# A change to a kernel

A Trainium2 kernel in Tile. Each change is traced through the code before it is run; then its result is given, and at the end why.

## The inputs

From the reference program:

~~~python
D_MODEL = 2048
BATCH = 1
SEQ = 256
DEPTH = 1
CTX_LEN = 256
GRID_W = 64
HEAD_DIM = D_MODEL // 16
N_HEADS_A = 8
N_KV_A = 2
GQA_GROUP = N_HEADS_A // N_KV_A
WINDOW = 128
BLOCK = 128
N_HEADS_B = 8
NB_ROWS = 8
NB_COLS = 16
D_FF = ((8 * D_MODEL // 3 + 255) // 256) * 256
CONV_W = 3
ROPE_BASE = 10000.0
EPS = 1e-6
NEG_INF = -1e30
W_QA = N_HEADS_A * HEAD_DIM
W_KA = N_KV_A * HEAD_DIM
W_B = N_HEADS_B * HEAD_DIM
SPLIT_WIDTHS = (W_QA, W_KA, W_KA, W_B, W_B, W_B, D_MODEL, D_MODEL)
SPLIT_POINTS = tuple(sum(SPLIT_WIDTHS[:i + 1]) for i in range(len(SPLIT_WIDTHS) - 1))
D_IN = sum(SPLIT_WIDTHS)
kernel_name = 'hybrid_dit_window_gqa_natten_convffn'
_drawn_inputs = setup_inputs
def setup_inputs(seed: int = 0) -> dict:
    key = jax.random.key(seed)
    ks = jax.random.split(key, 20)
    def nrm(k, shape, scale):
        return jax.random.normal(k, shape, jnp.float32) * scale
    def gain(k):
        return 1.0 + nrm(k, (DEPTH, D_MODEL), 0.05)
    return {
        'x': nrm(ks[0], (BATCH, SEQ, D_MODEL), 1.0),
        'c': nrm(ks[1], (BATCH, D_MODEL), 1.0),
        'ctx': nrm(ks[2], (BATCH, CTX_LEN, D_MODEL), 1.0),
        'c_ctx': nrm(ks[3], (D_MODEL,), 1.0),
        'w_mod': nrm(ks[4], (DEPTH, D_MODEL, 6 * D_MODEL), D_MODEL ** -0.5),
        'b_mod': nrm(ks[5], (DEPTH, 6 * D_MODEL), 0.01),
        'g_attn_pre': gain(ks[6]),
        'g_attn_post': gain(ks[7]),
        'g_ffn_pre': gain(ks[8]),
        'g_ffn_post': gain(ks[9]),
        'w_in': nrm(ks[10], (DEPTH, D_MODEL, D_IN), D_MODEL ** -0.5),
        'sink_a': nrm(ks[11], (DEPTH, N_HEADS_A), 1.0),
        'rpb_b': nrm(ks[12], (DEPTH, N_HEADS_B, 2 * NB_ROWS - 1, 2 * NB_COLS - 1), 0.5),
        'w_br_a': nrm(ks[13], (DEPTH, W_QA, D_MODEL), W_QA ** -0.5),
        'w_br_b': nrm(ks[14], (DEPTH, W_B, D_MODEL), W_B ** -0.5),
        'w_o': nrm(ks[15], (DEPTH, D_MODEL, D_MODEL), D_MODEL ** -0.5),
        'w_up': nrm(ks[16], (DEPTH, D_MODEL, 2 * D_FF), D_MODEL ** -0.5),
        'conv_w': nrm(ks[17], (DEPTH, CONV_W, 2 * D_FF), CONV_W ** -0.5),
        'conv_b': nrm(ks[18], (DEPTH, 2 * D_FF), 0.01),
        'w_down': nrm(ks[19], (DEPTH, D_FF, D_MODEL), D_FF ** -0.5),
    }
def setup_inputs(seed=0):
    import zlib
    import numpy as np
    out = dict(_drawn_inputs(seed))
    spreads = {}
    factors = {'b_mod': 2.933, 'sink_a': 8.0, 'conv_b': 8.0}
    for name, (base, spread) in spreads.items():
        noise = np.random.default_rng([zlib.crc32(name.encode()), seed]).standard_normal(out[name].shape)
        drawn = base * np.exp(spread * noise) if base else spread * noise
        out[name] = jnp.asarray(drawn.astype(out[name].dtype))
    for name, factor in factors.items():
        out[name] = (out[name] * factor).astype(out[name].dtype)
    return out
~~~

## The kernel

This version passes the check below. Parts that the changes do not touch are left out, as marked.

~~~python
from contextlib import ExitStack
import numpy as np
import concourse.bass as bass
import concourse.tile as tile
from concourse import mybir
from concourse._compat import with_exitstack
from concourse.masks import make_identity
F32 = mybir.dt.float32
F32R = mybir.dt.float32r
AF = mybir.ActivationFunctionType
ALU = mybir.AluOpType
P = 128
D = 2048
KT = D // P
S = 256
L = 256
T2 = S + L
HD = 128
NHA, NKVA, NHB = 8, 2, 8
GRP = NHA // NKVA
DFF = 5632
FT = DFF // P
NMOD = 96
EPS = 1e-6
NEG = -1e30
SCALE = HD ** -0.5
C_BMOD = 0
# ... lines 28 to 31 left out
C_CW = 160
C_CB = C_CW + 3 * 2 * FT
C_SINK = C_CB + 2 * FT
NCOL = C_SINK + NHA
B_V = 0
B_Q = 10
B_BR = B_Q + 16
B_WO = B_BR + 48
B_UP = B_WO + 16
B_DN = B_UP + 88
NBLK = B_DN + 44
NK1 = 6
NK2 = NKVA + NHB - NK1
ND = 4
SW = (KT - ND) * P // 4
KW = (NKVA + NHB) * P
@with_exitstack
def layer_kernel(ctx, tc, xc, xt, ccol, crow, wm_sc, wm_sd, wm_sh, wm_b, cols, wk, wkt, ws, rope, mask_a, bias_b, out):
    nc = tc.nc
    sync = nc.sync
    cp = ctx.enter_context(tc.tile_pool(name="cp", bufs=1))
    wp = ctx.enter_context(tc.tile_pool(name="wp", bufs=2))
    up = ctx.enter_context(tc.tile_pool(name="up", bufs=2))
    ps = ctx.enter_context(tc.tile_pool(name="ps", bufs=1, space=bass.MemoryType.PSUM))
    def acc(name):
        return ps.tile([P, 512], F32, tag="a", bufs=6, name=name)
    def bank(name):
        return ps.tile([P, 512], F32, tag="b", bufs=2, name=name)
    col = cp.tile([P, NCOL], F32, name="col")
    cc = cp.tile([P, KT, 32], F32, name="cc")
    ident = cp.tile([P, P], F32, name="ident")
    modx = cp.tile([P, 64], F32, name="modx")
    gcol = cp.tile([P, 2, KT], F32, name="gcol")
    bgc = cp.tile([P, KT], F32, name="bgc")
    eps = cp.tile([P, 1], F32, name="eps")
    nc.gpsimd.memset(cc, 0.0)
    nc.gpsimd.memset(eps, EPS)
    make_identity(nc, ident)
    sel = cp.tile([P, 2], F32, name="sel")
    nc.vector.tensor_reduce(
        out=sel[:], in_=ident[:].rearrange("p (j w) -> p w j", j=4)[:, 0:2, :], axis=mybir.AxisListType.X, op=ALU.add)
    c2 = col[:, C_CW : C_CW + 2 * KT].rearrange("p (k v) -> p k v", v=2)
    cp.tile([P, 80], F32, name="rim")
    nc.scalar.dma_start(out=c2, in_=ccol)
    nc.scalar.activation(cc[:, :, 0:2], c2, AF.Silu)
    x1d = tc.dram_tile([P, 2, D], F32, name="x1d")
    sild = tc.dram_tile([2 * KT, P], F32, name="sild")
    ggd = tc.dram_tile([2, KT, P], F32, name="ggd")
# ... lines 80 to 82 left out
    def raw_block(src, shape=(P, 2048), parts=1):
        nraw[0] += 1
        r = wp.tile([P, 2048], F32, tag="raw", bufs=4, name=f"raw{nraw[0]}")
        n = int(np.prod(shape[1:]))
        v = r[:, :n]
        for q in range(0, n, n // parts):
            w = slice(q, q + n // parts) if parts > 1 else slice(None)
            sync.dma_start(out=v[:, w] if len(shape) == 2 else v.rearrange("p (a b) -> p a b", a=shape[1]), in_=src[:, w] if parts > 1 else src)
        return v
    def split(hi, lo, src, after=None):
        with ExitStack() as es:
            if after:
                es.enter_context(tc.issue_after(after[0]))
            a_ = nc.scalar.activation(hi, src, AF.Copy)
        with ExitStack() as es:
            if after:
                es.enter_context(tc.issue_after(after[1]))
            v_ = nc.vector.tensor_tensor(out=lo, in0=src, in1=hi, op=ALU.subtract)
        return a_.ins, v_.ins
    def halves(r, off, pool=None, after=None):
        n = r.shape[-1]
        b = 1 if pool else 2
        h, lo = (
            (pool or wp).tile([P, 2048 + 128], F32R, tag=f"w{q}", bufs=b, name=f"w{q}{nraw[0]}")[:, off : off + 2048]
            for q in "hl")
        for q in (slice(0, n // 2), slice(n // 2, n)):
            last[:] = split(h[:, q], lo[:, q], r[:, q], after)
        return h, lo
    srcs = [(wk[k, :, : NK1 * P], (P, NK1 * P)) for k in range(2)]
    srcs += [(wk[2 * g : 2 * g + 2, :, : NK1 * P].rearrange("k p n -> p k n"), (P, 2, NK1 * P)) for g in range(1, 8)]
    b0 = len(srcs)
    srcs += [(ws[i], (P, 2048)) for i in range(NBLK)]
    raws, parts, nblk, place, queue, last = {}, {q: None for q in range(b0)}, [b0], {}, {}, []
    def load_to(i):
        for q in range(min(i, len(srcs) - 1) + 1):
            if q not in raws:
                raws[q] = raw_block(*srcs[q])
    def split_to(i):
        load_to(i)
        for q in range(min(i, len(srcs) - 1) + 1):
            if q not in parts:
                parts[q] = halves(raws[q], 8 if q - b0 < B_Q else 0, place.get(q), queue.get(q))
    def block(ahead=2, split=True):
        i = nblk[0]
        nblk[0] += 1
        split_to(i + 1 if split else i)
        load_to(i + ahead)
        return parts[i]
    def mm2(pt, wh, wl, act, k0, n, kk0, first, last, step=P, off=0):
        for i in range(n):
            a = act[:, kk0 + i]
            w = slice((k0 + i) * step + off, (k0 + i) * step + off + P)
            nc.tensor.matmul(pt[:, :], wh[:, w], a, start=first and i == 0, stop=False, skip_group_check=True)
            nc.tensor.matmul(pt[:, :S], wl[:, w], a[:, 0], start=False, stop=last and i == n - 1, skip_group_check=True)
    def add_halves(out_, pt, nm):
        t = up.tile([P, S], F32, tag="half", bufs=2, name=f"half_{nm}")
        a_ = nc.scalar.activation(t[:], pt[:, S:], AF.Copy)
        v_ = nc.vector.tensor_tensor(out=out_, in0=pt[:, :S], in1=t[:], op=ALU.add)
        return a_.ins, v_.ins
    def rstd_of(pt, dst):
        nc.scalar.activation(dst, pt, AF.Sqrt, scale=1.0 / D, bias=eps[:, 0:1])
        nc.vector.reciprocal(dst, dst)
    held, mod_end = [], [48]
    def load_mod():
        if nmod[0] + len(held) < mod_end[0]:
            held.append(raw_block(wm_b[nmod[0] + len(held)]))
    def mods(n, row, ahead=1):
        for _ in range(min(n, mod_end[0] - nmod[0])):
            if not held:
                load_mod()
            r = held.pop(0)
            j = nmod[0]
            nmod[0] += 1
            if ahead:
                load_mod()
            nc.vector.scalar_tensor_tensor(
                out=r, in0=r, scalar=1.0, in1=row, op0=ALU.mult, op1=ALU.mult, accum_out=modx[:, j : j + 1])
    def silu_row(pool, tag="crb", bufs=1, v=0, like=F32):
        r = pool.tile([P, D + (0 if like == F32 else 128)], like, tag=tag, bufs=bufs, name=f"crb{v}_{nmod[0]}")
        r = r if like == F32 else r[:, :D].bitcast(F32)
        sync.dma_start(out=r, in_=sild[v * KT : v * KT + KT].rearrange("a b -> (a b)").partition_broadcast(P))
        return r
    def warm_sqrt(src, nm):
        t = up.tile([P, 1], F32, tag="warm", bufs=1, name=f"warm_{nm}")
        nc.scalar.activation(t[:], src, AF.Sqrt)
    def gain_cols(i, j0, g0, pool):
        g = pool.tile([P, 120], F32, tag="gr", bufs=1, name=f"gr{i}")[:, :KT]
        nc.vector.tensor_tensor(
            out=g, in0=modx[:, j0 : j0 + KT], in1=col[:, C_BMOD + 32 + j0 : C_BMOD + 32 + j0 + KT], op=ALU.add)
        nc.vector.tensor_tensor(out=g, in0=g, in1=col[:, g0 : g0 + KT], op=ALU.mult)
        return g
    def gain_dram(i, g):
        pt = bank(f"ptg{i}")
        nc.tensor.transpose(pt[:KT, :P], g, ident[:])
        e = up.tile([P, P], F32, tag="half", bufs=2, name=f"ge{i}")
        nc.scalar.activation(e[:KT, :], pt[:KT, :P], AF.Copy)
        sync.dma_start(out=ggd[i], in_=e[:KT, :])
    def gain_row(i, dst):
        sync.dma_start(out=dst, in_=ggd[i].rearrange("a b -> (a b)").partition_broadcast(P))
    def keep_busy(n, nm):
        pt = bank(f"busy_{nm}")
        for _ in range(n):
            nc.tensor.matmul(pt[:, :P], ident[:], ident[:], start=True, stop=True)
    zs = ExitStack()
    with ExitStack() as mx:
        hp = mx.enter_context(tc.tile_pool(name="hp", bufs=1))
        hx = hp.tile([P, KT, 2, S], F32R, name="hx")
        with ExitStack() as at:
            ap = at.enter_context(tc.tile_pool(name="ap", bufs=1, side="right"))
            kT = ap.tile([P, NKVA + NHB, T2], F32, name="kT")
            ones = kT[:, 0, :P]
            nc.gpsimd.memset(ones, 1.0)
            def rope_of(t, which, nm):
                tr = up.tile([P, S], F32, tag="half", bufs=2, name=f"tr_{nm}")
                for a, b in ((0, 64), (64, 0)):
                    nc.scalar.activation(tr[a : a + 64, :], t[b : b + 64, :], AF.Copy)
                nc.vector.tensor_tensor(out=t, in0=t, in1=rp[:, 2 * which], op=ALU.mult)
                nc.vector.tensor_tensor(out=tr[:], in0=tr[:], in1=rp[:, 2 * which + 1], op=ALU.mult)
                nc.vector.tensor_tensor(out=t, in0=t, in1=tr[:], op=ALU.add)
            kv = at.enter_context(ExitStack())
            hcp = kv.enter_context(tc.tile_pool(name="hcp", bufs=1))
            hc = hcp.tile([P, KT, 2, L], F32R, name="hc")
            shc = hcp.tile([P, 2, KT], F32, name="shc")
            hh = (hx, hc)
            st = kv.enter_context(ExitStack())
            sp = st.enter_context(tc.tile_pool(name="sp", bufs=1, side="right"))
            xn = sp.tile([P, KT, T2], F32, name="xn")
            ssq = sp.tile([P, T2], F32, tag="ssq", bufs=1, name="ssq")
            Gc = sp.tile([P, KT, 2], F32, name="Gc")
            sh0 = sp.tile([P, ND, 2], F32, name="sh0")
            rsc = {}
            def load_sc(k):
                if k < KT:
                    rsc[k] = raw_block(wm_sc[k], parts=1 if k else 2)
            def load_xn(k, n=2):
                if k < KT:
                    sync.dma_start(out=xn[:, k : k + n], in_=xc[:, k : k + n])
            load_sc(0)
            load_to(0)
            load_xn(0, 1)
            sync.dma_start(out=col[:, :C_CW], in_=cols[:, :C_CW])
            load_sc(1)
            load_xn(1, 1)
            load_to(1)
            nc.vector.scalar_tensor_tensor(
                out=bgc[:], in0=col[:, C_BMOD + KT : C_BMOD + 2 * KT], scalar=1.0,
                in1=col[:, C_GPRE1 : C_GPRE1 + KT], op0=ALU.add, op1=ALU.mult)
            def narrow(k, n):
                pm = bank(f"pm{k}")
                for t in range(n):
                    for q in range(KT):
                        j = q % 4
                        nc.tensor.matmul(
                            pm[32 * j : 32 * j + 32, t * P : t * P + P], cc[:, q, :], rsc[k + t][:, q * P : q * P + P],
                            start=q < 4, stop=q >= KT - 4, skip_group_check=True)
                return pm
            def evacuated(k, n, pm):
                ev = up.tile([P, 2 * P], F32, tag="half", bufs=2, name=f"ev{k}")
                e_ = nc.scalar.activation(ev[:, : n * P], pm[:, : n * P], AF.Copy)
                if k == 0:
                    queue[0] = (e_.ins, e_.ins)
                return ev
            def scale_of(k, n, ev):
                pt = bank(f"ptm{k}")
                for t in range(n):
                    nc.tensor.matmul(pt[:, 2 * t : 2 * t + 2], ev[:, t * P : t * P + P], sel[:], start=True, stop=True)
                for t in range(n):
                    nc.vector.tensor_scalar(
                        out=Gc[:, k + t, :], in0=pt[:, 2 * t : 2 * t + 2], scalar1=col[:, C_GPRE1 + k + t : C_GPRE1 + k + t + 1],
                        scalar2=bgc[:, k + t : k + t + 1], op0=ALU.mult, op1=ALU.add)
                for t in range(k, k + n):
                    for v in range(2):
                        h_, x_, g_ = hh[v][:, t], xn[:, t, v * S : v * S + S], Gc[:, t, v : v + 1]
                        a_ = nc.scalar.activation(h_[:, 0], x_, AF.Copy, scale=g_)
                        v_ = nc.vector.scalar_tensor_tensor(
                            out=h_[:, 1], in0=x_, scalar=g_, in1=h_[:, 0], op0=ALU.mult, op1=ALU.subtract)
                return a_.ins, v_.ins
            def squares(k, after):
                sq = sp.tile([P, 2, T2], F32, tag="sq", bufs=2, name=f"sq{k}")
                with tc.issue_after(after):
                    nc.scalar.activation(sq[:], xn[:, k : k + 2], AF.Square)
                if k:
                    nc.vector.tensor_tensor(out=sq[:, 0], in0=sq[:, 0], in1=sq[:, 1], op=ALU.add)
                    nc.vector.tensor_tensor(out=ssq[:], in0=ssq[:], in1=sq[:, 0], op=ALU.add)
                else:
                    nc.vector.tensor_tensor(out=ssq[:], in0=sq[:, 0], in1=sq[:, 1], op=ALU.add)
            ru = {}
            def load_unit(u):
                if u < KT + KT // 2:
                    ru[u] = sp.tile([P, 2, T2], F32, tag="sq", bufs=2, name=f"ru{u}").rearrange("p a b -> p (a b)")
                    k = 2 * (u - KT)
                    sync.dma_start(
                        out=ru[u].rearrange("p (a b) -> p a b", a=2),
                        in_=wk[k : k + 2, :, NK1 * P :].rearrange("k p n -> p k n"))
            def unit(u):
                if u < KT:
                    n, raw = NK1 * P, raws[u if u < 2 else 1 + u // 2]
                    o = u % 2 * n if u > 1 else 0
                else:
                    n, raw, o = 2 * NK2 * P, ru.pop(u), 0
                h = wp.tile([P, 2048 + 128], F32R, tag="wh", bufs=2, name=f"ku{u}")
                step = 2 * P if u == 0 else n
                for q in range(0, n, step):
                    split(h[:, q : q + step], h[:, n + q : n + q + step], raw[:, o + q : o + q + step], queue.get(u))
                return h[:, :n], h[:, n : 2 * n]
            shrow, rsd, ndot = [], {}, [0]
            junk = kT[:, NK1:].rearrange("p a b -> p (a b)")
            def load_sd(t):
                if t < ND:
                    rsd[t] = sp.tile([P, D], F32, tag="sd", bufs=1, name=f"sd{t}")
                    sync.dma_start(out=rsd[t], in_=wm_sd[t])
            def dot(after=None):
                t, v = divmod(ndot[0], 2)
                ndot[0] += 1
                with ExitStack() as es:
                    if after:
                        es.enter_context(tc.issue_after(after))
                    nc.vector.scalar_tensor_tensor(
                        out=rsd[t][:] if v else junk, in0=rsd[t][:], scalar=1.0, in1=shrow[v], op0=ALU.mult, op1=ALU.mult,
                        accum_out=sh0[:, t, v : v + 1])
                if v:
                    nc.vector.tensor_scalar(
                        out=shc[:, :, t], in0=sh0[:, t], scalar1=col[:, C_BMOD + t : C_BMOD + t + 1], scalar2=None, op0=ALU.add)
                    load_sd(t + 1)
            def keys(pk, wh, wl, o, k):
                w = slice(o, o + P)
                for a, wt in ((0, wh), (1, wh), (0, wl)):
                    for v in range(2):
                        nc.tensor.matmul(
                            pk[:, v * S : v * S + S], wt[:, w], hh[v][:, k, a],
                            start=k == 0 and a == 0 and wt is wh and v == 0, stop=k == KT - 1 and wt is wl,
                            skip_group_check=True)
            order = st.enter_context(ExitStack())
# ... lines 316 to 323 left out
            for k in range(KT):
# ... lines 325 to 334 left out
                if k == 2:
                    cr = sp.tile([P, D], F32, tag="sd", bufs=1, name="cr")[: 2 * KT, :P]
# ... lines 337 to 351 left out
                for i in range(NK1):
# ... lines 353 to 368 left out
                    if k == KT - 2 and i == 3:
                        pss = bank("pss")
                        nc.tensor.matmul(pss[:], ones, ssq[:], start=True, stop=True)
                        rs = sp.tile([P, T2], F32, tag="ssq", bufs=1, name="rs")
# ... lines 373 to 375 left out
            def whole(k):
                for v in range(2):
                    h_, x_, s_ = hh[v][:, k], xn[:, k, v * S : v * S + S], shc[:, v, k : k + 1]
                    nc.scalar.activation(h_[:, 0], x_, AF.Identity, bias=s_)
                    nc.vector.scalar_tensor_tensor(
                        out=h_[:, 1], in0=x_, scalar=s_, in1=h_[:, 0], op0=ALU.add, op1=ALU.subtract)
# ... lines 382 to 384 left out
            for k in range(KT):
# ... lines 386 to 411 left out
                for i in range(k % 4 == 1, NK2):
                    keys(pk[i], *units[KT + k // 2], (k % 2) * NK2 * P + i * P, k)
                    if k == KT - 2 and i < 2:
# ... lines 415 to 417 left out
                        ev = up.tile([P, 2 * P], F32, tag="half", bufs=2, name=f"evsh{i}")
# ... lines 419 to 429 left out
                    if k == KT - 1 and i == 2:
                        pt = bank("ptsd")
                        nc.tensor.transpose(pt[: 2 * KT, :P], shc[:].rearrange("p a b -> p (a b)"), ident[:])
                        ev = up.tile([P, 2 * P], F32, tag="half", bufs=2, name="evsd")
# ... lines 434 to 442 left out
            vp = at.enter_context(tc.tile_pool(name="vp", bufs=1, side="right"))
            vv = vp.tile([P, 4, 1280], F32, name="vv")
            cbp = kv.enter_context(tc.tile_pool(name="cbp", bufs=1))
            rp = vp.tile([P, 4, S], F32, name="rp")
            sync.dma_start(out=rp, in_=rope)
            shr = []
            for v in range(2):
                shr.append(cbp.tile([P, D], F32, tag="row", bufs=2, name=f"shr{v}"))
                sync.dma_start(out=shr[v], in_=shd[v].partition_broadcast(P))
            junk = cbp.tile([P, D], F32, name="junk")
            kb = cbp.tile([P, NKVA + NHB, 2], F32, name="kb")
# ... lines 454 to 456 left out
            def key_bias(i):
                for v in range(2):
                    o_ = slice(v * S, v * S + S)
                    nc.scalar.activation(kT[:, i, o_], kT[:, i, o_], AF.Identity, bias=kb[:, i, v : v + 1])
# ... lines 461 to 499 left out
            bzp = at.enter_context(tc.tile_pool(name="bzp", bufs=1, side="right"))
            bz = bzp.tile([P, 7, S], F32, name="bz")
            sync.dma_start(out=bz[:, 0:2], in_=mask_a)
            nc.gpsimd.memset(bz[:, 6], 0.0)
            gq = mx.enter_context(tc.tile_pool(name="gq", bufs=2))
            sgs, gpool = {}, [gq]
            op = mx.enter_context(tc.tile_pool(name="op", bufs=1))
            ob = op.tile([P, 2 * NHA, S], F32, name="ob")
            at2 = at.enter_context(tc.tile_pool(name="at2", bufs=2, side="right"))
            def gate_done(j, i):
                def f(pg):
                    g = gpool[j > 1].tile([P, S], F32, tag=f"g{i}", bufs=3 if j > 1 else 2, name=f"g{j}_{i}")
                    add_halves(g[:], pg, f"g{j}_{i}")
                    sgs[j, i] = g
                return f
            qs, ra = {}, {}
            def q_split(hd, t):
                qs[hd] = at2.tile([P, 2, S], F32R, tag="q", bufs=3, name=f"q{hd}")
                split(qs[hd][:, 0], qs[hd][:, 1], t)
            def q_rope(hd):
                if hd < NHA:
                    t = ra.pop(hd)
                    rope_of(t[:], 0, f"q{hd}")
                    q_split(hd, t[:])
            def q_done(hd):
                def f(pq):
                    qt_ = at2.tile([P, S], F32, tag="rq", bufs=1, name=f"rq{hd}")
                    if hd < NHA:
                        ra[hd] = qt_
                        add_halves(qt_[:], pq, f"q{hd}")
                    else:
                        t = up.tile([P, S], F32, tag="half", name=f"qb{hd}")
                        nc.scalar.activation(t[:], pq[:, S:], AF.Copy, scale=SCALE)
                        nc.vector.scalar_tensor_tensor(
                            out=qt_[:], in0=pq[:, :S], scalar=SCALE, in1=t[:], op0=ALU.mult, op1=ALU.add)
                        q_split(hd, qt_[:])
# ... lines 536 to 538 left out
            def fill(half):
                if half == 0:
                    n = len(todo)
                    if not n:
                        return
                    cur[:] = [block(2), acc(f"pq{n}"), todo.pop(0)]
                if cur:
                    (wh, wl), pq, done = cur
                    mm2(pq, wh, wl, hx, 8 * half, 8, 8 * half, half == 0, half == 1)
                    if half == 1:
                        done(pq)
                        cur.clear()
            pTs, sms, ks, vs = {}, {}, {}, {}
            def keys_of(hd):
                i = NHB + hd // GRP if hd < NHA else hd - NHA
                if i not in ks:
                    ks[i] = [at2.tile([P, T2], F32R, tag=f"k{q}", bufs=1, name=f"k{q}_{i}") for q in range(2)]
                    split(ks[i][0][:], ks[i][1][:], kT[:, i])
                return ks[i]
            def vals_of(hd):
                i = hd // GRP if hd < NHA else 2 + hd - NHA
                if i not in vs:
                    vs[i] = [at2.tile([P, 4, P], F32R, tag=f"v{q}", bufs=1, name=f"v{q}_{i}") for q in range(2)]
                    split(vs[i][0][:], vs[i][1][:], vv[:, :, i * P : i * P + P])
                return vs[i]
            def scores(hd):
# ... lines 565 to 569 left out
                st_ = at2.tile([P, 2, 4], F32, tag="st", bufs=3, name=f"st{hd}")
                for qt in range(2):
# ... lines 572 to 575 left out
                    sm = sms[hd, qt] = at2.tile([P, T2], F32, tag="sm", bufs=4, name=f"sm{hd}_{qt}")
# ... lines 577 to 586 left out
                    nc.vector.reciprocal(z, z)
                    nc.vector.tensor_scalar(out=sm[:], in0=sm[:], scalar1=z, scalar2=None, op0=ALU.mult)
            def transposes(hd):
                pT = pTs[hd] = at2.tile([P, 4, 2, S], F32R, tag="pT", bufs=1, name=f"pT{hd}")
                for qt in range(2):
                    pt = bank(f"pt{hd}_{qt}")
                    for b in range(4):
                        nc.tensor.transpose(pt[:, b * P : b * P + P], sms[hd, qt][:, b * P : b * P + P], ident[:])
                    cs = slice(qt * P, qt * P + P)
                    split(pT[:, :, 0, cs], pT[:, :, 1, cs], pt[:].rearrange("p (b q) -> p b q", b=4))
            def values(hd):
                vh, vl = vals_of(hd)
                po = acc(f"po{hd}")
                for b in range(4):
                    for q, (v_, a) in enumerate(((vh, 0), (vh, 1), (vl, 0))):
                        nc.tensor.matmul(
                            po[:, :S], v_[:, b], pTs[hd][:, b, a], start=b == 0 and q == 0, stop=b == 3 and q == 2)
                nc.scalar.activation(ob[:, hd], po[:, :S], AF.Copy)
            NH = NHA + NHB
            fill(0)
# ... lines 607 to 628 left out
        zp = zs.enter_context(tc.tile_pool(name="zp", bufs=1, side="right"))
        zz = zp.tile([P, KT, 2, S], F32R, name="zz")
        br = zs.enter_context(ExitStack())
        gp = br.enter_context(tc.tile_pool(name="gp", bufs=2, side="right"))
        gpool.append(gp)
        crb = silu_row(gp)
        oab = gp.tile([P, 2 * NHA, 2, S], F32R, bufs=1, name="oab")
        def gate(j, i):
            wh, wl = block()
            pg = acc(f"pg{j}_{i}")
            mm2(pg, wh, wl, hx, 0, KT, 0, True, True)
            mods(1 if (j, i) not in ((1, 1), (2, 0)) else 0, crb[:])
            gate_done(j, i)(pg)
            nc.scalar.activation(sgs[j, i][:], sgs[j, i][:], AF.Sigmoid)
        for j in range(KT):
# ... lines 644 to 661 left out
            for i in range(2):
                pb = acc(f"pb{j}_{i}")
                mm2(pb, wh, wl, oab, i * 8, 8, i * 8, True, True)
                t = gp.tile([P, S], F32, tag="bt", name=f"bt{j}_{i}")
                add_halves(t[:], pb, f"b{j}_{i}")
                nc.vector.tensor_tensor(out=sg[i][:], in0=sg[i][:], in1=t[:], op=ALU.mult)
            nc.vector.tensor_tensor(out=sg[0][:], in0=sg[0][:], in1=sg[1][:], op=ALU.add)
            split(zz[:, j, 0], zz[:, j, 1], sg[0][:])
        br.close()
    def norm_gain(act, nk, yg, grow, ss, nm, lead, done, extra=None):
        for c in range(4):
            py = [acc(f"py_{nm}{c}_{t}") for t in range(2)]
            cs = slice(c * 512, c * 512 + 512)
            def part(wts, g, t):
                wh, wl = wts
                for kk in range(4):
                    k = 4 * g + kk
                    w = slice(kk * 512, kk * 512 + 512)
                    for q, (a, wt) in enumerate(((0, wh), (1, wh), (0, wl))):
                        nc.tensor.matmul(
                            py[t][:], act[:, k, a, t * P : t * P + P], wt[:, w],
                            start=k == 0 and q == 0, stop=k == nk - 1 and q == 2)
            def close(t, after=None):
                with ExitStack() as es:
                    if after:
                        es.enter_context(tc.issue_after(after))
                    nc.scalar.activation(yg[:, t, cs], py[t][:], AF.Square, accum_out=ss[:, t, c : c + 1])
                nc.vector.tensor_tensor(out=yg[:, t, cs], in0=py[t][:], in1=grow[:, cs], op=ALU.mult)
            n = nk // 4
            for g in range(n if c < 3 else n - lead):
                wts = block(3)
                for t in range(2):
                    part(wts, g, t)
                if extra:
                    extra(c, g)
            if c < 3:
                for t in range(2):
                    close(t)
                if c == 1:
                    warm_sqrt(ss[:, 0, 0:1], nm)
            else:
                wts, after = [], None
                for g in range(n - lead, n):
                    wts.append(block(3))
                    part(wts[-1], g, 0)
                for t in range(2):
                    if t:
                        for i, g in enumerate(range(n - lead, n)):
                            part(wts[i], g, 1)
                    close(t, after)
                    after = done(t)
    def rstd_tok(ss, r):
        nc.vector.tensor_reduce(out=r, in_=ss[:, :3], axis=mybir.AxisListType.X, op=ALU.add)
        nc.vector.tensor_scalar(out=r, in0=r, scalar1=1.0 / D, scalar2=EPS, op0=ALU.mult, op1=ALU.add)
        nc.scalar.activation(r, ss[:, 3:4], AF.Sqrt, scale=1.0 / D, bias=r)
        nc.vector.reciprocal(r, r)
    hs = ctx.enter_context(ExitStack())
    h2p = hs.enter_context(tc.tile_pool(name="h2p", bufs=1))
    h2 = h2p.tile([P, KT, 2, S], F32R, name="h2")
    with ExitStack() as ys:
        yp = ys.enter_context(tc.tile_pool(name="yp", bufs=1))
        x1 = yp.tile([P, 2, D], F32, name="x1")
        def beside(c, g):
            if g == 2 and c in (1, 2):
                sync.dma_start(out=x1[:, c - 1], in_=xt[:, c - 1])
            if c < 3 and g:
                mods(1, crb[:], (c, g) != (2, 3))
            if (c, g) == (2, 3):
                nc.vector.tensor_tensor(
                    out=modx[:, 16:48], in0=modx[:, 16:48], in1=col[:, C_BMOD + 48 : C_BMOD + 80], op=ALU.add)
                nc.vector.scalar_tensor_tensor(
                    out=gcol[:, 1, :], in0=modx[:, 32:48], scalar=1.0, in1=col[:, C_GPRE2 : C_GPRE2 + KT],
                    op0=ALU.add, op1=ALU.mult)
        yg = yp.tile([P, 2, D], F32, name="yg")
        grow = yp.tile([P, D], F32, name="grow")
        ss = yp.tile([P, 2, 2, 4], F32, name="ss")
        r = yp.tile([P, 2, 52], F32, name="r")
        crb = silu_row(yp)
        gain_row(0, grow)
        place[b0 + B_UP - 1] = yp
        def residual(t):
            rstd_tok(ss[:, 0, t], r[:, 0, t : t + 1])
            for c in range(4):
                cs = slice(c * 512, c * 512 + 512)
                v_ = nc.vector.scalar_tensor_tensor(
                    out=x1[:, t, cs], in0=yg[:, t, cs], scalar=r[:, 0, t : t + 1], in1=x1[:, t, cs],
                    op0=ALU.mult, op1=ALU.add)
                a_ = nc.scalar.activation(yg[:, t, cs], x1[:, t, cs], AF.Square, accum_out=ss[:, 1, t, c : c + 1])
            if t == 0:
                rstd_tok(ss[:, 1, t], r[:, 1, t : t + 1])
                return a_.ins
            else:
                v_ = v_.ins
                for c in range(3):
                    with tc.issue_after(v_):
                        v_ = scaled(0, c)
                with tc.issue_after(v_):
                    rstd_tok(ss[:, 1, t], r[:, 1, t : t + 1])
                scaled(1, 0)
                a_ = scaled(1, 1)
                scaled(1, 2)
                with tc.issue_after(a_):
                    a_ = scaled(0, 3)
                with tc.issue_after(a_):
                    scaled(1, 3)
                for q in range(2):
                    sync.dma_start(out=x1d[:, q], in_=x1[:, q])
        def scaled(t, c):
            cs = slice(c * 512, c * 512 + 512)
            if c == 3 or (t, c) == (1, 1):
                return nc.scalar.activation(yg[:, t, cs], x1[:, t, cs], AF.Copy, scale=r[:, 1, t : t + 1]).ins
            return nc.vector.tensor_scalar(
                out=yg[:, t, cs], in0=x1[:, t, cs], scalar1=r[:, 1, t : t + 1], scalar2=None, op0=ALU.mult).ins
        norm_gain(zz, KT, yg, grow, ss[:, 0], "o", 2, residual, beside)
        zs.close()
        pu = [acc(f"pu0_{i}") for i in range(4)]
        keep_busy(26, "2")
        def turned(pt, j, o):
            for t in range(2):
                nc.tensor.transpose(pt[:, o + t * P : o + t * P + P], yg[:, t, j * P : j * P + P], ident[:])
        pt0 = acc("ptx0b")
        for b in range(8):
            pt = (acc if b % 2 else bank)(f"ptx{b}")
            for f in range(2):
                turned(pt, 2 * b + f, f * S)
                if b == f == 0:
                    turned(pt0, 0, 0)
            for f in range(2):
                j = 2 * b + f
                g_, s_ = gcol[:, 1, j : j + 1], modx[:, 16 + j : 17 + j]
                px = pt[:, f * S : f * S + S]
                t_ = up.tile([P, S], F32, tag="half", bufs=2, name=f"h2t{j}")
                if j % 2:
                    nc.scalar.activation(t_[:], px, AF.Identity, scale=g_, bias=s_)
                else:
                    nc.vector.tensor_scalar(out=t_[:], in0=px if j else pt0[:, :S], scalar1=g_, scalar2=s_, op0=ALU.mult, op1=ALU.add)
                a_ = nc.scalar.activation(h2[:, j, 0], px, AF.Identity, scale=g_, bias=s_)
                v_ = nc.vector.tensor_tensor(out=h2[:, j, 1], in0=t_[:], in1=h2[:, j, 0], op=ALU.subtract)
                if j == 3:
                    queue[b0 + B_UP + 1] = (a_.ins, v_.ins)
    fp = ctx.enter_context(tc.tile_pool(name="fp", bufs=1, side="right"))
    cv = hs.enter_context(tc.tile_pool(name="cv", bufs=2))
    crb = silu_row(cv)
    mod_end[0] = 64
    ff = fp.tile([P, FT, 2, S], F32R, name="ff")
    def evac(pu, f):
        u = cv.tile([P, S], F32, tag="u", name=f"u{f}")
        return u, add_halves(u[:], pu, f"u{f}")
    def conv(u, f, i):
        a = cv.tile([P, S], F32, tag=f"a{i}", name=f"a{f}")
        cw = [col[:, C_CW + 3 * f + q : C_CW + 3 * f + q + 1] for q in range(3)]
        nc.scalar.activation(a[:], u[:], AF.Identity, scale=cw[1], bias=col[:, C_CB + f : C_CB + f + 1])
        nc.vector.scalar_tensor_tensor(
            out=a[:, 1:], in0=u[:, : S - 1], scalar=cw[0], in1=a[:, 1:], op0=ALU.mult, op1=ALU.add)
        nc.vector.scalar_tensor_tensor(
            out=a[:, : S - 1], in0=u[:, 1:], scalar=cw[2], in1=a[:, : S - 1], op0=ALU.mult, op1=ALU.add)
        return a
    def gate(j, a, g):
        nc.scalar.activation(g[:], g[:], AF.Silu)
        nc.vector.tensor_tensor(out=a[:], in0=a[:], in1=g[:], op=ALU.mult)
        split(ff[:, j, 0], ff[:, j, 1], a[:])
    for g in range(4):
        wh, wl = block(3)
        for kk in range(4):
            k = 4 * g + kk
            for i in range(4):
                mm2(pu[i], wh, wl, h2, kk, 1, k, k == 0, k == KT - 1, step=512, off=i * P)
    def early(j):
        gate(j, *(conv(evac(pu[2 * j + i], j + i * FT)[0], j + i * FT, i) for i in range(2)))
    late, p, aa = [lambda: early(0), lambda: late.append(lambda: early(1))], None, {}
    for j in range(2, FT + 1):
        for i in range(2):
            now, late = late, []
            if p is not None:
                j_, i_ = (j, 0) if i else (j - 1, 1)
                f = j_ + i_ * FT
                u, queue[nblk[0] + 1] = evac(p, f)
                def rest(u=u, f=f, j=j_, i=i_):
                    aa[j, i] = conv(u, f, i)
                    if i:
                        late.append(lambda: gate(j, aa.pop((j, 0)), aa.pop((j, 1))))
                now.append(rest)
            if j < FT:
                wh, wl = block(3)
            with tc.issue_after(last[0]), tc.issue_after(last[1]):
                for fn in now:
                    fn()
                mods(i if j % 2 == 0 and j > 3 else 0, crb[:])
                if (j, i) == (40, 0):
                    gr = gain_cols(1, 48, C_GPOST2, cv)
            if j == 43 and i == 0:
                gain_dram(1, gr)
            if j < FT:
                p = acc(f"pu{j}_{i}")
                mm2(p, wh, wl, h2, 0, KT, 0, True, True)
            else:
                p = None
    hs.close()
    yp = ctx.enter_context(tc.tile_pool(name="yp2", bufs=1))
    x1 = yp.tile([P, 2, D], F32, name="x1b")
    sync.dma_start(out=x1, in_=x1d)
    yg = yp.tile([P, 2, D], F32, name="yg2")
    grow = yp.tile([P, D], F32, name="grow2")
    ss = yp.tile([P, 2, 4], F32, name="ss_2")
    r = yp.tile([P, 2], F32, name="r_2")
    gain_row(1, grow)
    def finish(t):
        rstd_tok(ss[:, t], r[:, t : t + 1])
        for c in range(4):
            cs = slice(c * 512, c * 512 + 512)
            nc.vector.scalar_tensor_tensor(
                out=x1[:, t, cs], in0=yg[:, t, cs], scalar=r[:, t : t + 1], in1=x1[:, t, cs],
                op0=ALU.mult, op1=ALU.add)
            (sync if c % 2 else nc.scalar).dma_start(out=out[:, t, cs], in_=x1[:, t, cs])
    norm_gain(ff, FT, yg, grow, ss, "d", 2, finish)
def _constants():
    half = HD // 2
# ... lines 879 to 882 left out
    for a, pos in ((0, t // 64), (half, t % 64)):
        ang = inv[:, None] * pos.astype(np.float32)[None, :]
        for b, sgn in ((0, -1.0), (n, 1.0)):
            cos[a + b : a + b + n] = np.cos(ang)
# ... lines 887 to 889 left out
    rope = np.ascontiguousarray(np.stack([cos * sc, sin * sc, cos, sin], axis=1)[perm]).astype(np.float32)
    q, k = np.arange(S)[:, None], np.arange(S)[None, :]
    m = np.where(np.abs(k - q) <= 128, 0.0, NEG).astype(np.float32)
    mask = np.ascontiguousarray(m.reshape(2, P, S).transpose(1, 0, 2))
# ... lines 894 to 897 left out
    ok = (kc >= st) & (kc < st + 16)
    return rope, perm, mask, dr, dc, ok
_INS = ["xc", "xt", "ccol", "crow", "wm_sc", "wm_sd", "wm_sh", "wm_b", "cols", "wk", "wkt", "ws", "rope", "mask_a", "bias_b"]
def _layout(x, c, ctx, c_ctx, w_mod, b_mod, g_attn_pre, g_attn_post, g_ffn_pre, g_ffn_post,
# ... lines 902 to 905 left out
    def feat(a):
        return a.T.reshape(KT, P, -1).transpose(1, 0, 2)
    def cols_of(v):
        return v.reshape(-1, P).T
    def units(w):
        k, n = w.shape
        return w.reshape(k // P, P, n // P, P).transpose(2, 1, 0, 3)
    o = {}
    xf, cf = feat(x), feat(ctx)
# ... lines 915 to 923 left out
    o["cols"] = np.concatenate(
        [cols_of(f(b_mod)[0]), cols_of(f(g_attn_pre)[0]), cols_of(f(g_attn_post)[0]), cols_of(f(g_ffn_pre)[0]),
         cols_of(f(g_ffn_post)[0]), cw, cols_of(f(conv_b)[0]), np.broadcast_to(f(sink_a)[0][None, :], (P, NHA))],
        axis=1)
    ws = np.empty((NBLK, P, 2048), w_in.dtype)
# ... lines 929 to 933 left out
    def slabs(w, n):
        k = 2048 // n
        return w.reshape(-1, k, P, w.shape[1] // n, n).transpose(3, 0, 2, 1, 4).reshape(-1, P, 2048)
# ... lines 937 to 960 left out
    bias = np.where(ok[None], f(rpb_b)[0][:, dr, dc], np.float32(NEG)).astype(np.float32)
    o["bias_b"] = bias.reshape(NHB, 2, P, S).transpose(0, 2, 1, 3)
    return {k: np.ascontiguousarray(o[k]) for k in _INS}
def kernel(**inputs):
# ... lines 965 to 971 left out
    for name in _INS:
        a = laid[name]
        arrays[f"in_{name}_dram"] = a
        args.append(nc.dram_tensor(f"in_{name}_dram", a.shape, _mybir.dt.from_np(a.dtype), kind="ExternalInput").ap())
    args.append(nc.dram_tensor("out_0_dram", (P, 2, D), _mybir.dt.from_np(np.dtype("float32")), kind="ExternalOutput").ap())
# ... lines 977 to 982 left out
~~~

## The check

Each version is built for the chip and then run in the instruction-level simulator with its race detector on. The run must end, and the outputs must be finite and agree with the reference within bounds. A version can fail by a data race, a semaphore race, a deadlock, NaN or inf, wrong values, a read of memory that it has not written, or a refusal by the build. The simulator fills memory that was never written with NaN and refuses most reads of bytes that still belong to an earlier tile. Tile gives a tile its slot at its first write; tiles of one tag take their slots in the order in which the code first writes them, while other ready work may be reordered; a deadlock over slots is found when the kernel is built.

## Change 1, to the kernel above

~~~diff
--- before.py
+++ after.py
@@ -179,10 +179,11 @@
         sync.dma_start(out=ggd[i], in_=e[:KT, :])
     def gain_row(i, dst):
         sync.dma_start(out=dst, in_=ggd[i].rearrange("a b -> (a b)").partition_broadcast(P))
-    def keep_busy(n, nm):
-        pt = bank(f"busy_{nm}")
+    def keep_busy(n, nm, pt=None):
+        pt = bank(f"busy_{nm}") if pt is None else pt
         for _ in range(n):
-            nc.tensor.matmul(pt[:, :P], ident[:], ident[:], start=True, stop=True)
+            p_ = nc.tensor.matmul(pt[:, :P], ident[:], ident[:], start=True, stop=True)
+        return p_.ins
     zs = ExitStack()
     with ExitStack() as mx:
         hp = mx.enter_context(tc.tile_pool(name="hp", bufs=1))
@@ -713,8 +714,9 @@
     def rstd_tok(ss, r):
         nc.vector.tensor_reduce(out=r, in_=ss[:, :3], axis=mybir.AxisListType.X, op=ALU.add)
         nc.vector.tensor_scalar(out=r, in0=r, scalar1=1.0 / D, scalar2=EPS, op0=ALU.mult, op1=ALU.add)
-        nc.scalar.activation(r, ss[:, 3:4], AF.Sqrt, scale=1.0 / D, bias=r)
+        a_ = nc.scalar.activation(r, ss[:, 3:4], AF.Sqrt, scale=1.0 / D, bias=r)
         nc.vector.reciprocal(r, r)
+        return a_.ins
     hs = ctx.enter_context(ExitStack())
     h2p = hs.enter_context(tc.tile_pool(name="h2p", bufs=1))
     h2 = h2p.tile([P, KT, 2, S], F32R, name="h2")
@@ -739,64 +741,88 @@
         crb = silu_row(yp)
         gain_row(0, grow)
         place[b0 + B_UP - 1] = yp
+        dg = {}
         def residual(t):
             rstd_tok(ss[:, 0, t], r[:, 0, t : t + 1])
-            for c in range(4):
+            if t:
+                diagonal(0, t)
+                cs = slice(3 * 512, 4 * 512)
+                px = acc("px")
+                with tc.issue_after(keep_busy(8, "2")):
+                    nc.tensor.matmul(px[:], dg[0, t][:], yg[:, t, cs], start=True, stop=False)
+                p_ = nc.tensor.matmul(px[:], ident[:], x1[:, t, cs], start=False, stop=True)
+                dg["px"] = p_.ins
+            for c in range(3 if t else 4):
                 cs = slice(c * 512, c * 512 + 512)
                 v_ = nc.vector.scalar_tensor_tensor(
                     out=x1[:, t, cs], in0=yg[:, t, cs], scalar=r[:, 0, t : t + 1], in1=x1[:, t, cs],
                     op0=ALU.mult, op1=ALU.add)
-                a_ = nc.scalar.activation(yg[:, t, cs], x1[:, t, cs], AF.Square, accum_out=ss[:, 1, t, c : c + 1])
+                n = 3 if t and c == 1 else c
+                if t and c == 1:
+                    with tc.issue_after(a_.ins):
+                        a_ = nc.scalar.activation(yg[:, t, 3 * 512 :], px[:], AF.Square, accum_out=ss[:, 1, t, 1:2])
+                if t and c == 2:
+                    with tc.issue_after(v_.ins):
+                        v_ = nc.vector.scalar_tensor_tensor(
+                            out=yg[:, t, cs], in0=x1[:, t, cs], scalar=1.0, in1=x1[:, t, cs], op0=ALU.mult, op1=ALU.mult,
+                            accum_out=ss[:, 1, t, n : n + 1])
+                else:
+                    with tc.issue_after(a_.ins if t and c else v_.ins):
+                        a_ = nc.scalar.activation(yg[:, t, cs], x1[:, t, cs], AF.Square, accum_out=ss[:, 1, t, n : n + 1])
+            cs = slice(3 * 512, 4 * 512)
             if t == 0:
                 rstd_tok(ss[:, 1, t], r[:, 1, t : t + 1])
+                diagonal(1, t)
                 return a_.ins
+            with tc.issue_after(v_.ins):
+                e_ = rstd_tok(ss[:, 1, t], r[:, 1, t : t + 1])
+                diagonal(1, t)
+            with tc.issue_after(e_):
+                nc.scalar.activation(x1[:, t, cs], px[:], AF.Copy)
+            for q in range(2):
+                sync.dma_start(out=x1d[:, q], in_=x1[:, q])
+        def diagonal(n, t):
+            dg[n, t] = yp.tile([P, P], F32, name=f"dg{n}_{t}")
+            if n:
+                nc.vector.tensor_scalar(out=dg[n, t][:], in0=ident[:], scalar1=r[:, n, t : t + 1], scalar2=None, op0=ALU.mult)
             else:
-                v_ = v_.ins
-                for c in range(3):
-                    with tc.issue_after(v_):
-                        v_ = scaled(0, c)
-                with tc.issue_after(v_):
-                    rstd_tok(ss[:, 1, t], r[:, 1, t : t + 1])
-                scaled(1, 0)
-                a_ = scaled(1, 1)
-                scaled(1, 2)
-                with tc.issue_after(a_):
-                    a_ = scaled(0, 3)
-                with tc.issue_after(a_):
-                    scaled(1, 3)
-                for q in range(2):
-                    sync.dma_start(out=x1d[:, q], in_=x1[:, q])
-        def scaled(t, c):
-            cs = slice(c * 512, c * 512 + 512)
-            if c == 3 or (t, c) == (1, 1):
-                return nc.scalar.activation(yg[:, t, cs], x1[:, t, cs], AF.Copy, scale=r[:, 1, t : t + 1]).ins
-            return nc.vector.tensor_scalar(
-                out=yg[:, t, cs], in0=x1[:, t, cs], scalar1=r[:, 1, t : t + 1], scalar2=None, op0=ALU.mult).ins
+                nc.scalar.activation(dg[n, t][:], ident[:], AF.Copy, scale=r[:, n, t : t + 1])
         norm_gain(zz, KT, yg, grow, ss[:, 0], "o", 2, residual, beside)
         zs.close()
         pu = [acc(f"pu0_{i}") for i in range(4)]
-        keep_busy(26, "2")
-        def turned(pt, j, o):
-            for t in range(2):
-                nc.tensor.transpose(pt[:, o + t * P : o + t * P + P], yg[:, t, j * P : j * P + P], ident[:])
+        def turned(pt, j, o, t):
+            return nc.tensor.matmul(
+                pt[:, o + t * P : o + t * P + P], x1[:, t, j * P : j * P + P], dg[1, t][:], start=True, stop=True).ins
+        ptx = [bank(f"ptx{b}") for b in range(2)]
         pt0 = acc("ptx0b")
+        with tc.issue_after(dg["px"]):
+            p_ = turned(pt0, 0, 0, 0)
+        for j in range(4):
+            with tc.issue_after(p_):
+                p_ = turned(ptx[j // 2], j, j % 2 * S, 0)
+        with tc.issue_after(p_):
+            p_ = keep_busy(8, "3", pt0[:, S:])
         for b in range(8):
-            pt = (acc if b % 2 else bank)(f"ptx{b}")
+            pt = ptx[b] if b < 2 else (acc if b % 4 > 1 else bank)(f"ptx{b}")
             for f in range(2):
-                turned(pt, 2 * b + f, f * S)
-                if b == f == 0:
-                    turned(pt0, 0, 0)
+                for t in range(b < 2, 2):
+                    with tc.issue_after(p_):
+                        turned(pt, 2 * b + f, f * S, t)
+                        if b == f == 0:
+                            turned(pt0, 0, 0, 1)
             for f in range(2):
                 j = 2 * b + f
                 g_, s_ = gcol[:, 1, j : j + 1], modx[:, 16 + j : 17 + j]
                 px = pt[:, f * S : f * S + S]
                 t_ = up.tile([P, S], F32, tag="half", bufs=2, name=f"h2t{j}")
-                if j % 2:
-                    nc.scalar.activation(t_[:], px, AF.Identity, scale=g_, bias=s_)
-                else:
-                    nc.vector.tensor_scalar(out=t_[:], in0=px if j else pt0[:, :S], scalar1=g_, scalar2=s_, op0=ALU.mult, op1=ALU.add)
-                a_ = nc.scalar.activation(h2[:, j, 0], px, AF.Identity, scale=g_, bias=s_)
-                v_ = nc.vector.tensor_tensor(out=h2[:, j, 1], in0=t_[:], in1=h2[:, j, 0], op=ALU.subtract)
+                for q in (slice(0, P), slice(P, S)) if j == 0 else (slice(0, S),):
+                    if j % 2:
+                        nc.scalar.activation(t_[:, q], px[:, q], AF.Identity, scale=g_, bias=s_)
+                    else:
+                        nc.vector.tensor_scalar(
+                            out=t_[:, q], in0=(px if j else pt0)[:, q], scalar1=g_, scalar2=s_, op0=ALU.mult, op1=ALU.add)
+                    a_ = nc.scalar.activation(h2[:, j, 0, q], px[:, q], AF.Identity, scale=g_, bias=s_)
+                    v_ = nc.vector.tensor_tensor(out=h2[:, j, 1, q], in0=t_[:, q], in1=h2[:, j, 0, q], op=ALU.subtract)
                 if j == 3:
                     queue[b0 + B_UP + 1] = (a_.ins, v_.ins)
     fp = ctx.enter_context(tc.tile_pool(name="fp", bufs=1, side="right"))
~~~

### Trace

1. The hunks, in order.
   - `keep_busy` takes an optional `pt` and returns its last matmul.
   - `rstd_tok` returns its Sqrt instruction.
   - `residual(1)` forms chunk 3 on the PE in PSUM tile `px` (tag "a") from a diagonal `dg[0,1]` and `ident`. The slots of `ss[:,1,1,:]` are permuted, and `scaled` is removed.
   - `diagonal` adds three [128,128] F32 tiles to `yp`.
   - `turned` becomes a matmul of `x1` against `dg[1,t]`.
   - `ptx0`, `ptx1` (tag "b") and `pt0` (tag "a") are filled for t=0 first, with `keep_busy` into `pt0[:, S:]`.
   - The `h2` stage for j=0 runs in two column halves.

2. Space, summed because `yp` grows by 3·512 = 1536 bytes.
   - `cp`: 2080+2048+512+256+128+64+32+32+320 = 5472, with small tiles padded to 32.
   - `wp`: 4·8192 + 4·8704 = 67584. `up`: 2·1024+32 = 2080.
   - `zz` and `h2`: 32768 each.
   - `yp`: `x1` 16384, `yg` 16384, `grow` 8192, `ss` 64, `r` 416, `crb` 8192, and two placed halves 17408, giving 67040, now 68576.
   - The total is 209248. The Trainium skill's SBUF page gives about 208 KiB usable, so about 3,600 bytes remain for what the printed lines allocate.

3. Do the three `dg` tiles share one slot? They carry no tag, but have distinct names `dg1_0`, `dg0_1` and `dg1_1`, in a pool whose other untagged tiles are named too. Taken as separate slots, none waits for another. Sharing would make `dg0_1` wait for `dg1_0`, whose readers come later. The explicit names argue against that, though no printed line settles it absolutely.

4. The value of `px`. `nc.tensor.matmul(px[:], dg[0, t][:], yg[:, t, cs], start=True, stop=False)` gives diag(r)ᵀ·yg over 512 columns, one full bank. The `ident` matmul with `start=False, stop=True` adds `x1`. On the PSUM page of the Trainium skill, the first clears the bits and sets all 512 columns, and the second accumulates. `keep_busy(8, "2")` writes another bank. The result is r·yg + x1, the same value the old vector line made. `x1[:,1]` is still the loaded input there, since the `ident` matmul is traced before the t=1 loop. Operands are fp32 in SBUF and N=512 fits a bank.

5. Is every `ss[:,1,1,:]` element written once before `rstd_tok`?
   - c=0: n=0, ScalarE.
   - c=1: the square of `px` goes to `1:2`, then the square of chunk 1 goes to n=3.
   - c=2: n=2, VectorE with `accum_out`, in the mult/mult form that `mods` uses for a dot product.
   - The four slots hold chunks 0, 3, 2 and 1. `rstd_tok` reduces `[:3]` and adds slot 3 through the Sqrt, so order is immaterial. For t=0 the loop is four trips with n=c. The sums are complete.

6. Overwrites. The square of `px` writes `yg[:, 1, 1536:]` after the `dg` matmul read it in trace order, so Tile adds the write-after-read wait. The c=2 vector square overwrites `yg` after the preceding vector op consumed it. `nc.scalar.activation(x1[:, t, cs], px[:], AF.Copy)` replaces chunk 3 of `x1` after the `ident` matmul read it. The two `x1d` stores are traced after that Copy and therefore get the final row.

7. Names and `issue_after` edges. At t=1, c=0 the block names `v_.ins`, a vector instruction, and so adds no edge to the activation. At c=1, `a_` comes from c=0 and then from the `px` square. At c=2 the edge is to `v_` of the same trip. `e_` is the Sqrt, and the chunk-3 Copy follows it on ScalarE. On the PE the chain is busy_2, px, `ident` matmul, `pt0`, four t=0 turns, busy 3, then the t=1 turns. Every edge points back in trace order, as do the data dependencies. No cycle forms.

8. `turned`. out[f, tok'] = Σ_tok x1[tok, f]·dg[tok, tok'], so each output is x1·rstd transposed, the old transposed `yg`. `dg[1,0]` is written in `residual(0)` before `return`, and `dg[1,1]` under `issue_after(v_.ins)`. Both come from `ident` times `r[:, 1, t]`, finite with zeros off the diagonal. Features of chunk 3 (j=12..15, t=1) read the `x1` written by the Copy, a tracked dependency.

9. Coverage of the `ptx` columns. j=0..3 write t=0 into `ptx[j // 2]` at 0 and 256. For b<2, `range(b < 2, 2)` is [1], which writes 128 and 384. For b≥2 it is [0, 1]. `pt0` gets columns 0–127 from t=0, 128–255 from the b=f=0 call, and junk in 256–383 from `keep_busy`. Each start flag clears the bank's bits, but the PSUM page says data stay, and each product is a single overwriting matmul. Nothing accumulates on a cleared bit, and columns 0–255 of `pt0` remain intact.

10. Do the PSUM slots run out?
    - Tag "b" in write order: busy_2, ptx0, ptx1, ptx4, ptx5, two slots. busy_2 has no reader and is freed after its matmuls. ptx4 waits for the reads of ptx0, all traced earlier.
    - Tag "a": two `py`, `px`, `pt0`, ptx2, ptx3 fill six. ptx6 and ptx7 reuse the `py` slots, whose readers finished in `close`. The four `pu` tiles, called earlier, are first written after the loop and take `px`, `pt0`, ptx2, ptx3. `px`'s last reader is the chunk-3 Copy, which needs none of these later tiles.
    
    No slot deadlock follows.

11. Same-bank access for j=0. VectorE reads `(px if j else pt0)[:, q]`, which is `pt0`, while ScalarE reads `ptx0`, a different bank. The PE writes to both were traced before and Tile orders engines by bank. For q=(0..127) and (128..255) the slices of `t_`, `h2[:, 0, 0, q]` and `h2[:, 0, 1, q]` match, covering all 256. One vector input comes from PSUM. `queue` at j=3 still gets valid `a_`, `v_`.

12. `beside` is partly left out by note, but its printed lines write `gcol[:, 1]` and `modx[:, 16:48]` at (2, 3), ahead of use. Hidden callers of `keep_busy` fit the default argument.

13. Weighing. No fault was found. The riskiest new access is the PSUM accumulation of `px` with its later rewrite of `x1`, closed by `start=False, stop=True` on a fully set bank and by tracked dependencies. Residual doubt lies in the untagged `dg` tiles and the margin of about 3.5 KiB. The forecast is that the version will pass.

Verdict before the run: it passes the check (chance of passing: 87 in 100).

### Result

The version passed the check.

## Why change 1 passed

A near version deadlocked:

~~~text
DeadlockException: Deadlock detected!
Tile busy_3_7643 (needed by I-7644, InstMatmult from kernel.py::185) is waiting for a slot of tag 'b' of pool 'ps' (bufs=2); all of that tag's slots are held by ptx0_7635, ptx1_7636.
Tile raw195_7850 (needed by I-7851, InstDMACopy from kernel.py::90) is waiting for a slot of tag 'raw' of pool 'wp' (bufs=4); all of that tag's slots are held by raw191_7516, raw192_7536, raw193_7770, raw194_7810.
If the tiles on a line above must be live at the same time, raise bufs= for their tag or give some of them another tag.
  line 1003, in kernel: with _tile.TileContext(nc) as tc:
~~~

From that version to this one:

~~~diff
--- before.py
+++ after.py
@@ -180,6 +180,6 @@
     def gain_row(i, dst):
         sync.dma_start(out=dst, in_=ggd[i].rearrange("a b -> (a b)").partition_broadcast(P))
-    def keep_busy(n, nm):
-        pt = bank(f"busy_{nm}")
+    def keep_busy(n, nm, pt=None):
+        pt = bank(f"busy_{nm}") if pt is None else pt
         for _ in range(n):
             p_ = nc.tensor.matmul(pt[:, :P], ident[:], ident[:], start=True, stop=True)
@@ -802,5 +802,5 @@
                 p_ = turned(ptx[j // 2], j, j % 2 * S, 0)
         with tc.issue_after(p_):
-            p_ = keep_busy(8, "3")
+            p_ = keep_busy(8, "3", pt0[:, S:])
         for b in range(8):
             pt = ptx[b] if b < 2 else (acc if b % 4 > 1 else bank)(f"ptx{b}")
~~~

The tightest place is tag "b", which has `bufs=2`. Before the second `keep_busy`, `ptx = [bank(f"ptx{b}") for b in range(2)]` is half filled by the t=0 turns, so both slots are taken. They come free only after the h2 loop reads them, and those reads need the t=1 turns. The t=1 turns sit under `issue_after(p_)`, where `p_` is the last matmul of `keep_busy`.

A third "b" tile there closes a cycle. The near version called `keep_busy(8, "3")`, which took `bank("busy_3")`. The message says busy_3 waits for a slot of tag 'b' held by ptx0 and ptx1, so the edge makes it wait on its own successors. The line about raw195 is likely a follow-on of that stall.

In this version `keep_busy(8, "3", pt0[:, S:])` takes no slot. It writes columns 256 to 383 of `pt0`, a tag "a" tile already live. Only `pt0[:, :S]` is ever read. The PSUM page says a start flag clears the bank's bits and keeps its data, and every product in `pt0` is one `start=True` matmul, so columns 0 to 255 stand.

The rule is the two-slot tag from the code and the wait from the message. A simulator pass settles nothing about the chip; not run there.

The trace in hindsight. The forecast was right. Step 10 decided it: it lists the "b" tiles as busy_2, ptx0, ptx1, ptx4, ptx5, with no busy_3, and finds slots for all; step 9 shows why the `pt0` junk columns are harmless. Step 12 is false where it says that `beside` is partly left out by note: its `def` is printed whole, and its conclusion about `gcol` and `modx` stands. Step 2 recounts to 209248 bytes, leaving about 3,600 of about 208 KiB. Step 13 ranked `px` as the riskiest access, where the near version's run points to the second `keep_busy`. Step 3 was a guess about names; the pass settles it, since one shared slot would make `dg0_1` wait for readers of `dg1_0` that themselves follow `px`. The space margin is settled for the build too. Step 12 leaned on unseen callers of `keep_busy`.

To carry over. When a change keeps every slot of a PSUM tag half filled across an `issue_after` barrier, check that the instructions serving as the barrier need no new tile of that tag; here writing spare columns of a live tile avoided it.
